# A change to a kernel

A Trainium2 kernel in raw Bass. Each change is traced through the code before it is run; then its result is given, and at the end why.

## The inputs

From the reference program:

~~~python
D_MODEL = 2048
BATCH = 1
SEQ = 256
DEPTH = 1
CHUNK = 64
PLE_DIM = 256
DN_HEADS = 16
DN_HEAD_DIM = 128
DN_WIDTH = DN_HEADS * DN_HEAD_DIM
SHORT_CONV = 4
CONV_CH = D_MODEL
CONV_KERNEL = 31
N_BRANCHES = 2
EPS = 1e-6
IN_SIZES = (3 * DN_WIDTH,
            DN_WIDTH,
            DN_HEADS,
            DN_HEADS,
            2 * CONV_CH,
            CONV_CH,
            N_BRANCHES * D_MODEL)
IN_COLS = sum(IN_SIZES)
N_HEADS = 16
QK_NOPE_DIM = 128
ROPE_DIM = 64
V_HEAD_DIM = 128
Q_LORA_RANK = 512
KV_LORA_RANK = 512
MLA_WIDTH = N_HEADS * V_HEAD_DIM
CONV_WIDTH = D_MODEL
CONV_K = 3
ROPE_THETA = 10000.0
RMS_EPS = 1e-6
BLOCK_Q = 128
IN_SPLIT = [
    Q_LORA_RANK,
    KV_LORA_RANK,
    ROPE_DIM,
    MLA_WIDTH,
    CONV_WIDTH,
    CONV_WIDTH,
    CONV_WIDTH,
    CONV_WIDTH,
    D_MODEL,
    D_MODEL,
]
IN_TOTAL = sum(IN_SPLIT)
_drawn_inputs = setup_inputs
def setup_inputs(seed=0):
    out = dict(first_inputs(seed))
    for name, value in second_inputs(seed + 1).items():
        if name != "x":
            out[name + "_2"] = value
    return out
def setup_inputs(seed=0):
    import zlib
    import numpy as np
    out = dict(_drawn_inputs(seed))
    spreads = {}
    factors = {'b_gate': 8.0,
     'b_dw': 2.892,
     'ln_b': 6.536,
     'pre_norm_g_2': 2.822,
     'q_a_norm_g_2': 8.0,
     'kv_a_norm_g_2': 8.0,
     'post_norm_g_2': 5.432}
    for name, (base, spread) in spreads.items():
        noise = np.random.default_rng([zlib.crc32(name.encode()), seed]).standard_normal(out[name].shape)
        drawn = base * np.exp(spread * noise) if base else spread * noise
        out[name] = __import__('jax').numpy.asarray(drawn.astype(out[name].dtype))
    for name, factor in factors.items():
        out[name] = (out[name] * factor).astype(out[name].dtype)
    return out
~~~

## The kernel

This version passes the check below. Parts that the changes do not touch are left out, as marked.

~~~python
from contextlib import ExitStack
import concourse.bass as bass
from concourse import mybir
ALU = mybir.AluOpType
ACT = mybir.ActivationFunctionType
AX = mybir.AxisListType
F32 = mybir.dt.float32
F32R = mybir.dt.float32r
I32 = mybir.dt.int32
P = 128
TOK = 256
TT = TOK // P
# ... lines 13 to 15 left out
NJ = D // NB
CT = NB // P
# ... lines 18 to 26 left out
HEADS, DK = 16, 128
SEQ_CHUNK = 64
GH = 4
TAPS = 31
LEVELS = 5
NCH = TOK // SEQ_CHUNK
SCAN = 2 * (NCH - 1)
SHORT = 4
# ... lines 35 to 63 left out
N_ROWS = R_SC + 3 * SHORT
SQ_X, SQ_LN, SQ_MIX, SQ_PLE, SQ_X2, SQ_OUT = range(1, 7)
RSTD_X, RSTD_LN, RSTD_MIX, RSTD_PLE, RSTD_X2, RSTD_QA, RSTD_KV, RSTD_OUT = range(1, 9)
OP_HT, OP_X1, OP_H2, OP_LAT = 0, NJ, 2 * NJ, 3 * NJ
OP_M, OP_ATTN, OP_Y = 0, NJ, 2 * NJ
ROWS_X = 2 * TT
ROWS_PLE = ROWS_X + TT * NJ
TANH_ZB, TANH_Z, TANH_PLE, TANH_ZC, TANH_ZM = 0, NJ, 2 * NJ, 3 * NJ, 4 * NJ
MASK_IDENT, MASK_TRI, MASK_LVL, MASK_CAUSAL = range(1, 5)
# ... lines 73 to 79 stand in the diff
        self.kn, self.hn, self.bn = len(halves), sum(n for n, _ in halves), blocks
def plan():
    full = (2, HALF)
    order = [
        ("BA", 1, [(1, KT * 2 * HEADS)], 0),
# ... lines 85 to 115 left out
        self.eng, self.sem, self.n = eng, sem, 0
    def inc(self, ins):
        ins.then_inc(self.sem, 1)
        self.n += 1
    def wait(self, lag=0):
# ... lines 121 to 134 left out
def build_layer(nc, t, out):
# ... lines 136 to 138 left out
    def sem(name):
        if name not in sems:
            sems[name] = ctx.enter_context(nc.semaphore(name))
        return sems[name]
# ... lines 143 to 160 left out
    with ctx:
# ... lines 162 to 172 left out
        ones_mean = sb("ones_mean", [P, P])
# ... lines 174 to 186 left out
        with ExitStack() as st:
# ... lines 188 to 210 left out
                crow = sb("crow", [N_ROWS, D], F32, st2)
                crow2 = sb("crow2", [N_ROWS2, P], F32, st2)
            y = s1("y", [P, KT, TOK])
            szT = s1("szT", [P, KT, TOK])
            lnsq = s1("lnsq", [P, CT, TOK])
# ... lines 216 to 221 stand in the diff
            praw = s1("praw", [P, TT, NB])
            cpad = s1("cpad", [P, GH, SHORT - 1 + TOK])
            cy = s1("cy", [P, GH, TOK])
            cth = s1("cth", [P, TT, NB])
            qtok, qd = s1("qtok", [P, TT, GH, DK]), s1("qd", [P, TT, GH, DK])
            ktok, kb = s1("ktok", [P, TT, GH, DK]), s1("kb", [P, TT, GH, DK])
            kbe, ke = s1("kbe", [P, TT, GH, DK]), s1("ke", [P, TT, GH, DK])
            vb = s1("vb", [P, TT, GH, DK])
            sz = s1("sz", [P, TT, GH, DK])
            wq4 = s1("wq4", [P, 3, GH, SHORT])
# ... lines 232 to 242 left out
            state = s1("state", [P, GH, DK])
# ... lines 244 to 293 left out
        X = ctx.enter_context(nc.psum_tensor("aux", [P, 4, NB], F32))
        landed = [sem(f"raw_landed{i}") for i in range(RAW)]
        hi_ready, lo_ready, w_used = sem("hi_ready"), sem("lo_ready"), sem("w_used")
        acc_free = [sem("acc0_free"), sem("acc1_free")]
        def used(ph, hl, i=0):
# ... lines 299 to 386 left out
        def _(pool):
# ... lines 388 to 408 left out
            c.link(g.memset(ones_mean[:], 1.0 / D))
# ... lines 410 to 429 left out
            def rsqrt(dst, src, scale, ready, value, post=None):
                pool.wait_ge(ready, value)
                n = src.shape[-1]
                c.link(g.tensor_scalar(dst, src, scale, EPS, ALU.mult, ALU.add))
                c.link(g.tensor_tensor(dst, dst, neg_half[:, 0:1].to_broadcast([P, n]), ALU.pow))
# ... lines 435 to 437 left out
            rsqrt(stat[:, 2:4], stat[:, 0:2], 1.0 / D, sem("square_ready"), SQ_X)
# ... lines 439 to 446 left out
            bias(0)
            c.restart()
            with pool.Fori(0, PH["GLU"].iters) as i:
                gates_out(i)
# ... lines 451 to 456 stand in the diff
                g.tensor_tensor(lnt[:], lnt[:], szT[:, CT * q:CT * (q + 1)], ALU.mult).then_inc(sem("ln_out"), 1)
# ... lines 458 to 463 stand in the diff
                pool.wait_ge(sem("qk_square"), i * 2 + (n + 1))
                c.step()
                c.link(g.tensor_scalar(dcol[:, dst], dcol[:, src], 0.25, EPS, ALU.mult, ALU.add))
                c.link(g.tensor_tensor(dcol[:, dst], dcol[:, dst], neg_half[:, 0:1].to_broadcast([P, TT, GH]), ALU.pow))
                c.link(g.tensor_scalar(dcol[:, dst], dcol[:, dst], post, None, ALU.mult))
            def columns_q(i):
                heads = bass.ds(i * GH, GH)
                inverse_norm(i, 0, 8, 0, 0.5 * DK ** -0.5)
# ... lines 472 to 477 left out
            def columns_k(i, first):
                heads = bass.ds(i * GH, GH)
                inverse_norm(i, 2, 9, 1, 0.5)
                if not first:
# ... lines 482 to 485 left out
            def delta_norm(d):
                pool.wait_ge(sem("o_square"), d + 1)
                c.step()
                c.link(g.tensor_scalar(dcol[:, 10], dcol[:, 11], 1.0 / DK, EPS, ALU.mult, ALU.add))
                c.link(g.tensor_tensor(dcol[:, 10], dcol[:, 10], neg_half[:, 0:1].to_broadcast([P, TT, GH]), ALU.pow))
# ... lines 491 to 539 left out
            for j in range(NJ):
# ... lines 541 to 543 left out
                if j == 1:
                    rsqrt(stat[:, 6:8], stat[:, 4:6], 1.0 / D, sem("square_ready"), SQ_MIX)
            rsqrt(stat[:, 10:12], stat[:, 8:10], 0.25 / D, sem("square_ready"), SQ_PLE, post=0.5)
            rsqrt(stat[:, 14:16], stat[:, 12:14], 1.0 / D, sem("square_ready"), SQ_X2)
# ... lines 548 to 580 left out
            rsqrt(stat[:, 62:64], stat[:, 60:62], 1.0 / D, sem("square_ready"), SQ_OUT)
        @block.scalar
        def _(act):
            c = Chain(act, sem("act_order"))
            A = nc.scalar.activation
            def split(h, i=0, hn=0, kn=0):
# ... lines 587 to 591 left out
                nc.scalar.copy(w_hi[:, h % HL, 0:n], raw[:, k % RAW, x * HALF:x * HALF + n]).then_inc(hi_ready, 1)
            def ahead(ph, hl, i=0):
                split(ph.h0 + hl + LEAD, i, ph.hn, ph.kn)
            def sig(ins, name, value):
                ins.then_inc(sem(name), 1)
                act.wait_ge(sem(name), value)
# ... lines 598 to 612 left out
            def stationary_hi(dst, kt, bank, scale_col, tr_sem, tr_value, hi_sem, hi_value):
                act.wait_ge(tr_sem, tr_value)
                c.inc(A(dst[:, kt], X[:, bank, 0:TOK], ACT.Copy, scale=scale_col[0]))
                sig(A(dst[:, kt + 1], X[:, bank, TOK:2 * TOK], ACT.Copy, scale=scale_col[1]), hi_sem, hi_value)
# ... lines 617 to 643 left out
            def upad_copy(value):
                act.wait_ge(sem("uT_tr"), value)
                c.inc(nc.scalar.copy(upad[:, 0:2, TAPS - 1:], X[:, 0].rearrange("p (a b) -> p a b", a=2)))
                sig(nc.scalar.copy(upad[:, 2:4, TAPS - 1:], X[:, 1].rearrange("p (a b) -> p a b", a=2)), "upad_ready", value)
            def gate_tanh(kind, tile, ph, bl, i, value):
                act.wait_ge(acc_free[kind], freed(ph, bl, i))
                sig(A(tile[:], tile[:], ACT.Tanh, scale=0.5), f"gate{kind}_ready", value)
# ... lines 651 to 657 left out
            with act.Fori(0, ph.iters) as i:
                for hl in range(ph.hn):
                    ahead(ph, hl, i)
                    if hl == 3:
                        act.wait_ge(sem("conv_done"), i + 1)
# ... lines 663 to 672 left out
            for hl in range(ph.hn):
                ahead(ph, hl)
                if hl == 3:
                    act.wait_ge(sem("conv_done"), NJ)
# ... lines 677 to 685 left out
            def szT_copy(i, bl):
                act.wait_ge(sem("zT_tr"), i * 2 + (bl + 1))
                for q in range(2):
                    dst = szT[:, bass.ds(i * (2 * CT) + (bl * CT + 2 * q), 2)]
                    sig(A(dst, X[:, 2 + q].rearrange("p (a b) -> p a b", a=2), ACT.Copy, scale=0.25),
# ... lines 691 to 701 left out
            def own(ph, hl, i, first):
                for n, (evac, _, pad, (_, conv_end), silu, back) in enumerate(OWN):
                    if hl == back + 1 and n < 2:
                        dst = (qtok, ktok)[n]
                        act.wait_ge(sem("tok_tr"), i * 3 + (n + 1))
                        if not first:
# ... lines 708 to 730 stand in the diff
                act.wait_ge(sem("tok_tr"), i * 3 + 3)
                act.wait_ge(sem("cols_ready"), i + 1)
                for x in range(TT):
                    for h in range(GH):
                        ins = A(vb[:, x, h], X[:, 2 + x, h * DK:(h + 1) * DK], ACT.Copy, scale=dcol[:, 6, x, h:h + 1])
# ... lines 736 to 738 left out
            def z_tanh(ph, i):
                half_tanh(cth, 1, used(ph, 31, i), "tanh_ready")
            def bank_copies(dst, banks, tr, dv, name, per=2, at=0):
                for x in range(TT):
                    act.wait_ge(sem(tr), dv(per, at + x + 1))
                    sig(nc.scalar.copy(dst[:, x].rearrange("p h d -> p (h d)"), X[:, banks[x]]), name, dv(per, at + x + 1))
            def delta(hl, dv):
                if hl == 1:
                    bank_copies(kT, (0, 1), "kT_tr", dv, "kT_ready")
                if hl == 2:
                    for x in range(TT):
                        act.wait_ge(sem("decay_done"), dv(2, x + 1))
                        sig(A(decT[:, x].rearrange("p h i -> p (h i)"), X[:, x], ACT.Exp), "decT_ready", dv(2, x + 1))
# ... lines 752 to 758 left out
                if hl in (18, 20, 22, 24):
                    n = (hl - 18) // 2
                    x, rows = n // 2, slice(n % 2 * SEQ_CHUNK, (n % 2 + 1) * SEQ_CHUNK)
                    act.wait_ge(sem("o_done"), dv(4, n + 1))
                    sig(nc.scalar.copy(otok[rows, x].rearrange("p h d -> p (h d)"), X[rows, 1]), "o_ready", dv(4, n + 1))
                if hl == 25:
                    sig(A(xs[:].rearrange("p t h d -> p (t h d)"), otok[:].rearrange("p t h d -> p (t h d)"), ACT.Square), "o_sq", dv(2, 1))
                if hl == 27:
                    act.wait_ge(sem("o_rstd"), dv(1, 1))
                    for x in range(TT):
                        for h in range(GH):
                            ins = A(otok[:, x, h], otok[:, x, h], ACT.Copy, scale=dcol[:, 10, x, h:h + 1])
# ... lines 771 to 777 stand in the diff
                            "oT_hi", dv(2, q + 1))
            ph = PH["QKVZ"]
            def ln_values(q):
                act.wait_ge(sem("ln_norm"), q + 1)
                if q:
                    act.wait_ge(sem("ln_lo"), q)
                for a in range(CT):
                    kt = CT * q + a
                    c.inc(A(lnt[:, a], y[:, kt], ACT.Tanh, scale=lnh[:, kt, 0:1], bias=lnh[:, kt, 1:2]))
                for a in range(CT):
                    kt = CT * q + a
                    ins = A(lnsq[:, a], y[:, kt], ACT.Identity, scale=pc[:, kt, R_LNG:R_LNG + 1], bias=pc[:, kt, R_LNB:R_LNB + 1])
                    if a < CT - 1:
                        c.inc(ins)
                    else:
                        sig(ins, "ln_value", q + 1)
# ... lines 794 to 801 stand in the diff
                    sig(A(lnsq[:].rearrange("p a b -> p (a b)"), y[:, CT * q:CT * (q + 1)].rearrange("p a b -> p (a b)"), ACT.Square), "ln_sq", q + 1)
                if hl in (14, 18, 22, 26):
                    ln_values((hl - 14) // 4)
                if hl in (16, 20, 24, 28):
                    q = (hl - 16) // 4
# ... lines 807 to 809 left out
                    sig(nc.scalar.copy(luh[:].rearrange("p a b -> p (a b)"), lnt[:].rearrange("p a b -> p (a b)")), "ln_hi", q + 1)
# ... lines 811 to 828 left out
            def transposed_hi(banks, dst, tr, tr_value, name, value, scale):
                act.wait_ge(sem(tr), tr_value)
                for q in range(2):
                    sig(A(dst(q), X[:, banks[q]].rearrange("p (a b) -> p a b", a=2), ACT.Copy, scale=scale), name, value - 1 + q)
# ... lines 833 to 843 left out
            def evac_square(dst, ssq, scratch, ph, bl, i):
                s = (ph.b0 + bl) % 2
                act.wait_ge(w_used, used(ph, 8 * bl + 7, i))
                for x in range(TT):
                    c.link(nc.scalar.copy(dst(x), acc[:, s, x]))
                for x in range(TT):
                    A(scratch(x), dst(x), ACT.Square, accum_out=ssq(x)).then_inc(acc_free[s], 1)
                act.wait_ge(acc_free[s], freed(ph, bl, i))
            act.wait_ge(sem("p_tr"), 1)
            sig(nc.scalar.copy(pTh[:].rearrange("p a b -> p (a b)"), X[:, 2]), "p_hi", 1)
# ... lines 854 to 866 left out
            for hl in range(ph.hn):
                ahead(ph, hl)
                if hl % 2:
                    act.wait_ge(w_used, used(ph, hl))
                    for s in range(2):
                        for x in range(TT):
                            nc.scalar.copy(e[:, x, (hl - 1 + s) * NB:(hl + s) * NB], acc[:, s, x]).then_inc(acc_free[s], 1)
# ... lines 874 to 930 left out
            def heads_evac(dst, bl, i, n=NB):
                act.wait_ge(w_used, used(ph, 2 * bl + 1, i))
                for x in range(TT):
                    nc.scalar.copy(dst(x), acc[:, bl % 2, x, 0:n]).then_inc(acc_free[bl % 2], 1)
# ... lines 935 to 938 left out
            with act.Fori(0, ph.iters) as i:
                for hl in range(ph.hn):
# ... lines 941 to 960 left out
                    if hl == 16:
                        act.wait_ge(w_used, used(ph, 15, i))
                        for x in range(TT):
                            nc.scalar.copy(cg[:, x], acc[:, 0, x]).then_inc(acc_free[0], 1)
# ... lines 965 to 1019 left out
        def _(dve):
# ... lines 1021 to 1023 left out
            def sig(ins, name, value):
                ins.then_inc(sem(name), 1)
                dve.wait_ge(sem(name), value)
            def split(h, i=0, hn=0):
# ... lines 1028 to 1031 left out
                V.tensor_tensor(w_lo[:, h % HL, 0:n], raw[:, k % RAW, x * HALF:x * HALF + n],
                                w_hi[:, h % HL, 0:n].bitcast(F32), ALU.subtract).then_inc(lo_ready, 1)
# ... lines 1034 to 1037 left out
            def rep(ap, n):
                return ap.unsqueeze(1).to_broadcast([P, n, ap.shape[1]])
            th = lambda tile: tile[:].rearrange("p t h d -> p (t h) d")
            col = lambda k: dcol[:, k].rearrange("p t h -> p (t h)")
            flat = lambda tile: tile[:].rearrange("p a b -> p (a b)")
            banks = lambda b: X[:, b:b + 2].rearrange("p b (h d) -> p (b h) d", h=GH)
            def gated(dst, tanh, s, done, free):
                dve.wait_ge(w_used, done)
                for x in range(TT):
                    V.scalar_tensor_tensor(dst(x), tanh(x), 1.0, acc[:, s, x], ALU.add, ALU.mult).then_inc(acc_free[s], 1)
# ... lines 1048 to 1053 left out
            dve.sem_inc(sem("conv_done"), 1)
            dve.wait_ge(sem("row_sq"), ROWS_X)
            sig(V.tensor_tensor(stat[:, 0:2], stat[:, 40:42], stat[:, 42:44], ALU.add), "square_ready", SQ_X)
# ... lines 1057 to 1119 left out
            def gate_bias(kind, ph, bl, i, value):
                dve.wait_ge(sem("bias_landed"), 32 * value)
                dve.wait_ge(w_used, used(ph, 8 * bl + 7, i))
                for x in range(TT):
                    V.tensor_tensor((gtA, gtB)[kind][:, x], acc[:, kind, x], bgt[:, kind, :], ALU.add).then_inc(acc_free[kind], 1)
# ... lines 1125 to 1143 left out
            with dve.Fori(0, ph.iters) as i:
# ... lines 1145 to 1158 left out
                dve.sem_inc(sem("conv_done"), 1)
# ... lines 1160 to 1175 left out
            dve.sem_inc(sem("conv_done"), 1)
# ... lines 1177 to 1182 left out
            with dve.Fori(0, ph.iters) as i:
# ... lines 1184 to 1193 left out
                dve.sem_inc(sem("conv_done"), 1)
# ... lines 1195 to 1197 left out
            def own(ph, hl, i):
                if hl == 0:
                    for n in range(3):
                        c.link(V.tensor_copy(wq4[:, n], pc[:, bass.ds(i * GH, GH), R_SC + SHORT * n:R_SC + SHORT * (n + 1)]))
                for n, (_, _, _, (conv, conv_end), silu, back) in enumerate(OWN):
                    if hl == conv:
                        dve.wait_ge(sem("cpad_ready"), i * 3 + (n + 1))
                    if conv <= hl <= conv_end:
                        steps, m = [(k, h) for k in range(SHORT) for h in range(GH)], conv_end - conv + 1
                        for k, h in steps[16 * (hl - conv) // m:16 * (hl - conv + 1) // m]:
                            c.wait(GH - 1)
                            win, w = cpad[:, h, k:k + TOK], wq4[:, n, h, k:k + 1]
                            if k == 0:
                                c.inc(V.tensor_scalar(cy[:, h], win, w, None, ALU.mult))
                            else:
                                c.inc(V.scalar_tensor_tensor(cy[:, h], win, w, cy[:, h], ALU.mult, ALU.add))
                    if hl == conv_end:
                        c.wait()
# ... lines 1216 to 1230 stand in the diff
                dve.wait_ge(sem("tanh_ready"), i + (TANH_Z + 1))
                gated(lambda x: sz[:, x].rearrange("p h d -> p (h d)"), lambda x: cth[:, x], 1, used(ph, 31, i), freed(ph, 3, i))
            def delta(hl, dv):
                if hl == 0:
                    sig(V.tensor_tensor(th(gm), rep(tri_incl[:], TC2), over(col(7), P), ALU.mult), "gm_ready", dv(1, 1))
                if hl == 2:
                    c.link(V.tensor_tensor(th(qtok), th(qtok), over(col(0), DK), ALU.mult))
                    sig(V.tensor_tensor(th(qd), th(qtok), over(col(1), DK), ALU.mult), "q_scaled", dv(1, 1))
                if hl == 8:
                    c.inc(V.tensor_tensor(th(kbe), th(ktok), over(col(4), DK), ALU.mult))
                if hl == 10:
                    sig(V.tensor_tensor(th(ke), th(ktok), over(col(5), DK), ALU.mult), "k_scaled", dv(1, 1))
# ... lines 1243 to 1246 left out
                if hl == 3:
# ... lines 1248 to 1250 left out
                    c.inc(V.tensor_tensor(th(decT), th(decT), rep(tri_incl[:], TC2), ALU.mult))
                    c.link(V.tensor_tensor(th(xs), th(bf), rep(m1u[:], TC2), ALU.mult))
                    sig(V.tensor_tensor(th(uinv), rep(ident[:], TC2), th(xs), ALU.subtract), "uinv_ready", dv(1, 1))
# ... lines 1254 to 1259 left out
                for l in range(LEVELS):
                    if hl == 6 + 2 * l:
                        dve.wait_ge(sem("lx_done"), dv(LEVELS, l + 1))
                        sig(V.tensor_tensor(th(xs), banks(0), rep(lvl[:, l, :], TC2), ALU.mult), "xs_ready", dv(LEVELS, l + 1))
                    if hl == 7 + 2 * l:
# ... lines 1265 to 1269 left out
                        ins = V.tensor_tensor(late(uinv[:]), late(uinv[:]), late(bank4(0)), ALU.subtract)
                        if l < LEVELS - 1:
                            c.inc(ins)
                            ins = V.tensor_tensor(early(tinv[:]), early(tinv[:]), early(bank4(2)), ALU.subtract)
                        sig(ins, "inv_ready", dv(LEVELS, l + 1))
                        c.wait()
                for n in range(NCH):
                    x, rows = n // 2, slice(n % 2 * SEQ_CHUNK, (n % 2 + 1) * SEQ_CHUNK)
                    if hl == 17 + 2 * n and n:
                        dve.wait_ge(sem("scan_done"), dv(SCAN, 2 * n))
                        v = us[rows, x].rearrange("p h d -> p (h d)")
                        sig(V.tensor_tensor(v, v, X[rows, 0], ALU.subtract), "scan_ready", dv(SCAN, 2 * n))
                    if hl == 18 + 2 * n and n < NCH - 1:
# ... lines 1283 to 1285 left out
                        else:
                            for h in range(GH):
                                ins = V.scalar_tensor_tensor(state[:, h], state[:, h], degl[:, x, n % 2, h:h + 1],
                                                             X[:, 0, h * DK:(h + 1) * DK], ALU.mult, ALU.add)
                                if h < GH - 1:
                                    c.inc(ins)
                            sig(ins, "scan_ready", dv(SCAN, 2 * n + 1))
                            c.wait()
                if hl == 25:
                    dve.wait_ge(sem("o_sq"), dv(2, 1))
                    sig(V.tensor_reduce(col(11), th(xs), AX.X, ALU.add), "o_square", dv(1, 1))
# ... lines 1297 to 1303 stand in the diff
                                                   oh[:, 2 * q:2 * q + 2].bitcast(F32), ALU.mult, ALU.subtract), "oT_lo", dv(2, q + 1))
            dve.wait_ge(sem("gate_out"), 32 * NJ)
            c.link(V.memset(cpad[:, :, 0:SHORT - 1], 0.0))
            dve.sem_inc(sem("conv4_done"), 1)
            q4 = lambda tile, q: tile[:, CT * q:CT * (q + 1)]
# ... lines 1309 to 1331 stand in the diff
                    sig(V.scalar_tensor_tensor(lnt[:], lnt[:], 1.0, lnsq[:], ALU.add, ALU.mult), "ln_silu", q + 1)
                if hl in (17, 21, 25, 29):
                    q = (hl - 17) // 4
                    dve.wait_ge(sem("ln_hi"), q + 1)
                    sig(V.tensor_tensor(lul[:], lnt[:], luh[:].bitcast(F32), ALU.subtract), "ln_lo", q + 1)
# ... lines 1337 to 1359 left out
            def merge(i, bl):
# ... lines 1361 to 1363 left out
                sig(V.tensor_tensor(mtmp, mtmp, gy[:, :, bass.ds(i * (2 * NB) + bl * NB, NB)], ALU.add), "m_ready", i * 2 + (OP_M + bl + 1))
            def merged_lo(hi, lo, i, bl, base):
                for q in range(2):
                    dve.wait_ge(sem("m_hi"), i * 4 + (2 * (base + bl) + q + 1))
                    kt = bass.ds(i * (2 * CT) + (CT * bl + 2 * q), 2)
                    sig(V.scalar_tensor_tensor(lo[:, kt], X[:, q].rearrange("p (a b) -> p a b", a=2), 0.5,
                                               hi[:, kt].bitcast(F32), ALU.mult, ALU.subtract), "m_lo", i * 4 + (2 * (base + bl) + q + 1))
# ... lines 1371 to 1382 left out
            sig(V.tensor_tensor(flat(pTl), X[:, 2], flat(pTh).bitcast(F32), ALU.subtract), "p_lo", 1)
# ... lines 1384 to 1389 left out
            sig(V.tensor_reduce(stat[:, 4:6], squares(16), AX.X, ALU.add), "square_ready", SQ_MIX)
# ... lines 1391 to 1426 left out
            sig(V.tensor_reduce(stat[:, 8:10], squares(24), AX.X, ALU.add), "square_ready", SQ_PLE)
# ... lines 1428 to 1435 left out
            sig(V.tensor_reduce(stat[:, 12:14], squares(32), AX.X, ALU.add), "square_ready", SQ_X2)
# ... lines 1437 to 1587 left out
            sig(V.tensor_reduce(stat[:, 60:62], squares(52), AX.X, ALU.add), "square_ready", SQ_OUT)
# ... lines 1589 to 1598 left out
        def _(pe):
            T = nc.tensor
# ... lines 1601 to 1618 left out
            def narrow(ph, ops, n, bank):
                pe.wait_ge(lo_ready, LO_CREDIT + ph.h0 + 1)
                for x in range(TT):
                    for kt in range(KT):
                        for m, (a, w) in enumerate(((ops[0], w_hi), (ops[0], w_lo), (ops[1], w_hi))):
                            ins = T.matmul(X[:, bank, x * n:(x + 1) * n], a[:, kt, x * P:(x + 1) * P],
# ... lines 1625 to 1627 left out
            def channels_first(src, bank):
                for a in range(CT):
                    for x in range(TT):
                        ins = T.transpose(X[:, bank + a // 2, (a % 2) * TOK + x * P:(a % 2) * TOK + (x + 1) * P],
                                          src(x, a), ident[:])
                return ins
            def cols(tile):
                return lambda x, a: tile[:, x, a * P:(a + 1) * P]
# ... lines 1636 to 1638 left out
            for kt in range(KT):
                T.transpose(X[:, kt // 8, kt % 8 * N_ROWS:(kt % 8 + 1) * N_ROWS], crow[:, kt * P:(kt + 1) * P], ident[0:N_ROWS, 0:N_ROWS])
            T.transpose(X[:, 2, 0:N_ROWS2], crow2[:], ident[0:N_ROWS2, 0:N_ROWS2]).then_inc(sem("rows_tr"), 1)
            pe.wait_ge(sem("xn_ready"), TT)
            pe.wait_ge(sem("prep_ready"), PREP_PC)
            for m in range(KT // 2):
                if m >= 4:
                    pe.wait_ge(sem("op_lo"), 2 * OP_HT + m - 3)
                for a in range(2):
                    for x in range(TT):
                        ins = T.transpose(X[:, m % 4, a * TOK + x * P:a * TOK + (x + 1) * P], xt[:, x, (2 * m + a) * P:(2 * m + a + 1) * P], ident[:])
# ... lines 1650 to 1652 left out
            def log_decays():
                pe.wait_ge(sem("mask_ready"), MASK_TRI)
                pe.wait_ge(sem("prep_ready"), PREP_GLOG)
                for x in range(TT):
                    T.matmul(X[:, 3, 64 + x * HEADS:64 + (x + 1) * HEADS], tri_incl[:], glog[:, x], start=True, stop=True)
                    T.matmul(X[:, 3, 96 + x * HEADS:96 + (x + 1) * HEADS], same[:], glog[:, x], start=True, stop=True)
                    for n in range(2):
                        at = 128 + (2 * x + n) * HEADS
                        ins = T.matmul(X[:, 3, at:at + HEADS], half_ones[:, n, :], glog[:, x], start=True, stop=True)
                ins.then_inc(sem("gc_done"), 1)
            def u_transposed(ph, i):
                pe.wait_ge(acc_free[1], freed(ph, -1, i))
                channels_first(cols(u), 0).then_inc(sem("uT_tr"), 1)
# ... lines 1666 to 1682 left out
            with pe.Fori(0, ph.iters) as i:
                for hl in range(ph.hn):
                    model_half(ph, hl, i, r1)
                    if hl in (9, 15):
                        bl = hl // 15
                        pe.wait_ge(acc_free[bl], freed(ph, bl, i))
                        channels_first(cols(sz0), 2).then_inc(sem("zT_tr"), 1)
            ph = PH["QKVZ"]
            def own(ph, hl, i):
# ... lines 1692 to 1703 stand in the diff
                        ins.then_inc(sem("tok_tr"), 1)
            PAIRS = [(x, h) for x in range(TT) for h in range(GH)]
            def per_head(bank, lhsT, rhs):
                for x, h in PAIRS:
                    ins = T.matmul(X[:, bank + x, h * P:(h + 1) * P], lhsT[:, x, h], rhs[:, x, h], start=True, stop=True)
                return ins
            def per_head_tr(bank, src, name=None):
                for x, h in PAIRS:
                    ins = T.transpose(X[:, bank + x, h * P:(h + 1) * P], src[:, x, h], ident[:])
# ... lines 1713 to 1715 left out
            def delta(hl, dv, i=None):
# ... lines 1717 to 1721 left out
                if hl == 1:
                    pe.wait_ge(sem("kT_ready"), dv(2, 2))
                    pe.wait_ge(sem("gm_ready"), dv(1, 1))
                    for x in range(TT):
                        T.matmul(X[:, x], strict_lo[:], gm[:, x].rearrange("p h i -> p (h i)"), start=True, stop=True).then_inc(sem("decay_done"), 1)
# ... lines 1727 to 1757 left out
                if hl == 15:
                    pe.wait_ge(sem("inv_ready"), dv(LEVELS, LEVELS))
                    pe.wait_ge(sem("k_scaled"), dv(1, 1))
                    for x, h in PAIRS:
                        ins = T.matmul(X[:, x, h * P:(h + 1) * P], uinv[:, x, h], vb[:, x, h], start=True, stop=True)
                        if h == GH - 1:
                            ins.then_inc(sem("uw_done"), 1)
                    for x, h in PAIRS:
                        ins = T.matmul(X[:, 2 + x, h * P:(h + 1) * P], kbe[:, x, h], uinv[:, x, h], start=True, stop=True)
                        if h == GH - 1:
                            ins.then_inc(sem("uw_done"), 1)
                for n in range(NCH):
                    x, rows = n // 2, slice(n % 2 * SEQ_CHUNK, (n % 2 + 1) * SEQ_CHUNK)
                    hs = [slice(h * DK, (h + 1) * DK) for h in range(GH)]
                    if hl == 16 + 2 * n and n:
                        pe.wait_ge(sem("scan_ready"), dv(SCAN, 2 * n - 1))
                        for h in range(GH):
                            ins = T.matmul(X[:, 0, hs[h]], wT[:, x, h], state[:, h], start=True, stop=True)
                        ins.then_inc(sem("scan_done"), 1)
                    if hl == 17 + 2 * n:
                        if n == 0:
                            pe.wait_ge(sem("uw_ready"), dv(4, 4))
                        else:
                            pe.wait_ge(sem("scan_ready"), dv(SCAN, 2 * n))
                            pe.wait_ge(sem("o_ready"), dv(NCH, n))
                        for h in range(GH):
                            if n:
                                T.matmul(X[:, 1, hs[h]], qdT[:, x, h], state[:, h], start=True, stop=False)
                            ins = T.matmul(X[:, 1, hs[h]], qkT[:, x, h], us[:, x, h], start=n == 0, stop=True)
                        ins.then_inc(sem("o_done"), 1)
                        if n < NCH - 1:
# ... lines 1789 to 1795 stand in the diff
                model_half(ph, hl, 0, r1)
                if hl == 1:
                    pe.wait_ge(sem("conv_done"), NJ + 3)
# ... lines 1799 to 1813 stand in the diff
                    ins.then_inc(sem("rstd_rows"), 1)
                own(ph, hl, 0)
            with pe.Fori(1, NJ) as i:
                dv = lambda per, n: i * per + (n - per)
                for hl in range(ph.hn):
                    model_half(ph, hl, i, r1)
                    if hl == 9:
# ... lines 1821 to 1826 stand in the diff
            dv = lambda per, n: (NJ - 1) * per + n
            for hl in range(ph.hn):
                if hl < 8:
                    pe.wait_ge(sem(f"operand_landed{hl // 2}"), 32)
# ... lines 1831 to 1833 left out
            with pe.Fori(0, ph.iters) as i:
                for hl in range(ph.hn):
# ... lines 1836 to 1838 left out
                    if hl in (9, 15):
                        pe.wait_ge(sem("m_ready"), i * 2 + (OP_M + hl // 15 + 1))
                        channels_first(cols(mtmp), 0).then_inc(sem("m_tr"), 1)
            pe.wait_ge(sem("p_landed"), 16)
            for a in range(PLE // P):
                for x in range(TT):
                    ins = T.transpose(X[:, 2, a * TOK + x * P:a * TOK + (x + 1) * P], ptok[:, x, a * P:(a + 1) * P], ident[:])
# ... lines 1846 to 1853 left out
            for hl in range(ph.hn):
                n, kt = divmod(hl, 2)
                pe.wait_ge(lo_ready, LO_CREDIT + ph.h0 + hl + 1)
                for s in range(2):
                    if kt == 0:
                        pe.wait_ge(acc_free[s], 2 * ((ph.b0 + 2 * n + s) // 2))
                    for x in range(TT):
                        for m, (a, w) in enumerate(((pTh, w_hi), (pTh, w_lo), (pTl, w_hi))):
                            ins = T.matmul(acc[:, s, x], a[:, kt, x * P:(x + 1) * P], w[:, (ph.h0 + hl) % HL, s * NB:(s + 1) * NB],
                                           start=kt == 0 and m == 0, stop=kt == 1 and m == 2)
                ins.then_inc(w_used, 1)
            def operand(tile, base):
                for j in range(NJ):
# ... lines 1867 to 1869 left out
                    channels_first(lambda x, a: tile[:, x, j * NB + a * P:j * NB + (a + 1) * P], 2 * (j % 2)).then_inc(sem("op_tr"), 1)
# ... lines 1871 to 1882 left out
            for hl in range(ph.hn):
                model_half(ph, hl, 0, r2)
                if hl == 2:
                    pe.wait_ge(sem("kr_ready"), 1)
                    for x in range(TT):
                        ins = T.transpose(X[:, 3, x * P:(x + 1) * P], qr[:, x, 0:2].rearrange("p a n -> p (a n)"), ident[:])
                    ins.then_inc(sem("kr_tr"), 1)
                if hl == 3:
                    pe.wait_ge(sem("op_ready"), OP_LAT - OP_X1 + 1)
                    channels_first(cols(qa_t), 0).then_inc(sem("op_tr"), 1)
            pe.wait_ge(sem("op_ready"), OP_LAT - OP_X1 + 2)
            pe.wait_ge(sem("krT_ready"), 1)
            channels_first(cols(kva_t), 2).then_inc(sem("op_tr"), 1)
# ... lines 1896 to 1898 left out
            with pe.Fori(0, ph.iters) as i:
                for hl in range(ph.hn):
# ... lines 1901 to 1953 left out
                    if hl == 25:
                        pe.wait_ge(acc_free[1], freed(ph, 5, i))
                        channels_first(cols(cg), 0).then_inc(sem("u2_tr"), 1)
                    if hl == 39:
                        pe.wait_ge(acc_free[1], freed(ph, 7, i))
                        channels_first(cols(zs), 2).then_inc(sem("bz_tr"), 1)
            ph = PH["FZ"]
            with pe.Fori(0, ph.iters) as i:
                for hl in range(ph.hn):
                    model_half(ph, hl, i, r2)
                    if hl in (10, 15):
                        bl = hl // 15
                        pe.wait_ge(sem("m_ready"), i * 2 + (OP_ATTN + bl + 1))
                        channels_first(cols(oin[:, bl]), 0).then_inc(sem("m_tr"), 1)
# ... lines 1968 to 1977 left out
            with pe.Fori(0, ph.iters) as i:
                for hl in range(ph.hn):
# ... lines 1980 to 1982 left out
                    if hl in (9, 15):
                        pe.wait_ge(sem("m_ready"), i * 2 + (OP_Y + hl // 15 + 1))
                        channels_first(cols(thz), 0).then_inc(sem("m_tr"), 1)
# ... lines 1986 to 2004 left out
~~~

## The check

Each version is built for the chip and then run in the instruction-level simulator with its race detector on. The run must end, and the outputs must be finite and agree with the reference within bounds. A version can fail by a data race, a semaphore race, a deadlock, NaN or inf, wrong values, a read of memory that it has not written, or a refusal by the build. The simulator fills memory that was never written with NaN and refuses most reads of bytes that still belong to an earlier tile. The race detector takes semaphore waits and drains, with what follows from them, as order. Queue order serves between TensorE's matmuls and transposes, except in the row-tile case below; on another engine it does not order a compute instruction's write after an earlier compute instruction's read, whatever the distance. It also counts as data races, when nothing orders them, two engines on one PSUM bank and 32-partition quadrant, reads included; two matmuls from different row tiles of one tiling mode into one bank and quadrant; and two Pool instructions in which different Q7 cores both read or both write the same 16 partitions, the cores being counted from each operand's start partition. A wait on an engine's compute instruction covers its earlier compute instructions. Most reads of SBUF or PSUM bytes last written under another tensor's name are refused, padding included.

## Change 1, to the kernel above

~~~diff
--- before.py
+++ after.py
@@ -73,7 +73,8 @@
 PREP_ANGLE, PREP_PC, PREP_BA, PREP_GLOG, PREP_KEND = range(1, 6)
 TABLE_SIN, TABLE_SOFTPLUS, TABLE_EXP = range(1, 4)
 R2_QA, R2_KV, R2_DN, N_ROWS2 = 0, 4, 8, 9
-OWN = ((8, 9, 10, (11, 14), 15, 16), (17, 18, 19, (20, 22), 23, 23), (24, 25, 26, (27, 29), 30, 30))
+OWN = ((8, 9, 10, (11, 14), 15, 16), (16, 18, 19, (20, 22), 23, 24), (24, 25, 26, (27, 29), 30, 31))
+OWN_BANKS = (2, 2, 0)
 class Phase:
     def __init__(self, k0, h0, b0, iters, halves, blocks):
         self.k0, self.h0, self.b0, self.iters = k0, h0, b0, iters
@@ -216,6 +217,7 @@
             lnt = s1("lnt", [P, CT, TOK])
             luh, lul = s1("luh", [P, CT, TOK], F32R), s1("lul", [P, CT, TOK], F32R)
             var = s1("var", [P, TT])
+            rows = s1("rows", [P, TOK])
             rdiag = s1("rdiag", [P, TT, P])
         with ExitStack() as st:
             s1 = lambda n, shape, dt=F32: sb(n, shape, dt, st)
@@ -451,6 +453,12 @@
                 pool.wait_ge(sem("gate_out"), 32 * i + 32)
                 bias(i + 1)
             gates_out(3)
+            q4 = lambda q: y[:, CT * q:CT * (q + 1)]
+            row4 = rows[:].unsqueeze(1).to_broadcast([P, CT, TOK])
+            pool.wait_ge(sem("rows_ready"), 1)
+            pool.wait_ge(sem("conv_done"), NJ + 3)
+            for q in range(NJ):
+                g.tensor_tensor(q4(q), q4(q), row4, ALU.subtract).then_inc(sem("ln_centered"), 1)
             rsqrt(var[:], var[:], 1.0, sem("square_ready"), SQ_LN)
             def ln_out(q):
                 pool.wait_ge(sem("ln_silu"), q + 1)
@@ -458,6 +466,10 @@
                 pool.wait_ge(sem("ln_lo"), q + 1)
                 for n, tile in ((0, luh), (1, lul)):
                     pool.dma_start(uT_dram[n, q], tile[:].rearrange("p a b -> p (a b)")).then_inc(sem("uT_out"), 16)
+            pool.wait_ge(sem("rows_ready"), 2)
+            pool.wait_ge(sem("ln_centered"), NJ)
+            for q in range(NJ):
+                g.tensor_tensor(q4(q), q4(q), row4, ALU.mult).then_inc(sem("ln_norm"), 1)
             for q in range(NJ):
                 ln_out(q)
             def inverse_norm(i, dst, src, n, post):
@@ -708,23 +720,26 @@
                             act.wait_ge(sem(("qT_tr", "kT_tr")[n]), i * 2)
                         c.inc(nc.scalar.copy(dst[:, 0].rearrange("p h d -> p (h d)"), X[:, 2]))
                         sig(nc.scalar.copy(dst[:, 1].rearrange("p h d -> p (h d)"), X[:, 3]), "tok_ready", i * 2 + (n + 1))
-                        sig(A(cth[:].rearrange("p t n -> p (t n)"), dst[:].rearrange("p t h d -> p (t h d)"), ACT.Square),
+                        sig(A(cy[:].rearrange("p h n -> p (h n)"), dst[:].rearrange("p t h d -> p (t h d)"), ACT.Square),
                             "qk_sq", i * 2 + (n + 1))
                 for n, (evac, _, pad, (_, conv_end), silu, back) in enumerate(OWN):
                     if hl == evac:
                         if n or not first:
-                            act.wait_ge(sem("tok_tr"), i * 3 + n)
+                            act.wait_ge(sem("ch_tr"), i * 3 + n)
                         act.wait_ge(w_used, used(ph, 8 * n + 7, i))
                         for x in range(TT):
                             nc.scalar.copy(praw[:, x], acc[:, n % 2, x]).then_inc(acc_free[n % 2], 1)
                     if hl == pad:
                         act.wait_ge(sem("ch_tr"), i * 3 + (n + 1))
                         act.wait_ge(sem("conv4_done"), i * 3 + (n + 1))
-                        c.inc(nc.scalar.copy(cpad[:, 0:2, SHORT - 1:], X[:, 2].rearrange("p (a b) -> p a b", a=2)))
-                        sig(nc.scalar.copy(cpad[:, 2:4, SHORT - 1:], X[:, 3].rearrange("p (a b) -> p a b", a=2)),
+                        b = OWN_BANKS[n]
+                        c.inc(nc.scalar.copy(cpad[:, 0:2, SHORT - 1:], X[:, b].rearrange("p (a b) -> p a b", a=2)))
+                        sig(nc.scalar.copy(cpad[:, 2:4, SHORT - 1:], X[:, b + 1].rearrange("p (a b) -> p a b", a=2)),
                             "cpad_ready", i * 3 + (n + 1))
-                    if hl == (silu if n == 0 else conv_end):
+                    if hl == silu:
                         act.wait_ge(sem("conv4_done"), i * 3 + (n + 2))
+                        if n or not first:
+                            act.wait_ge(sem("tok_tr"), i * 3 + n)
                         sig(A(cth[:].rearrange("p t n -> p (t n)"), cy[:].rearrange("p h n -> p (h n)"), ACT.Tanh, scale=0.5),
                             "cth_ready", i * 3 + (n + 1))
             def values(i):
@@ -771,7 +786,7 @@
                             if (x, h) != (TT - 1, GH - 1):
                                 c.inc(ins)
                     sig(ins, "o_sq", dv(2, 2))
-                if hl == 29:
+                if hl == 30:
                     act.wait_ge(sem("oT_tr"), dv(1, 1))
                     for q in range(2):
                         sig(A(oh[:, 2 * q:2 * q + 2], X[:, q].rearrange("p (a b) -> p a b", a=2), ACT.Copy, scale=pc2[:, R2_DN:R2_DN + 1]),
@@ -794,8 +809,15 @@
             for hl in range(ph.hn):
                 ahead(ph, hl)
                 own(ph, hl, 0, True)
-                if 3 <= hl < 3 + NJ:
-                    q = hl - 3
+                if hl == 2:
+                    act.wait_ge(sem("mean_done"), 1)
+                    sig(nc.scalar.copy(rows[:], X[:, 0, 0:TOK]), "rows_ready", 1)
+                if hl == 11:
+                    act.wait_ge(sem("rstd_rows"), 1)
+                    act.wait_ge(sem("ln_centered"), NJ)
+                    sig(nc.scalar.copy(rows[:], X[:, 1, 0:TOK]), "rows_ready", 2)
+                if 4 <= hl < 4 + NJ:
+                    q = hl - 4
                     act.wait_ge(sem("ln_centered"), q + 1)
                     if q:
                         act.wait_ge(sem("ln_sq_used"), q)
@@ -1216,15 +1238,14 @@
                         dve.sem_inc(sem("conv4_done"), 1)
                     if hl == silu:
                         dve.wait_ge(sem("cth_ready"), i * 3 + (n + 1))
-                        sig(V.scalar_tensor_tensor(flat(praw), flat(cth), 1.0, flat(cy), ALU.add, ALU.mult), "s_ready", i * 3 + (n + 1))
+                        sig(V.scalar_tensor_tensor(flat(cth), flat(cth), 1.0, flat(cy), ALU.add, ALU.mult), "s_ready", i * 3 + (n + 1))
                     if hl == back + 2 and n < 2:
                         dve.wait_ge(sem("qk_sq"), i * 2 + (n + 1))
-                        sig(V.tensor_reduce(col(8 + n), cth[:].rearrange("p t (h d) -> p (t h) d", h=GH), AX.X, ALU.add),
+                        sig(V.tensor_reduce(col(8 + n), cy[:].rearrange("p a n -> p (a n)").rearrange("p (m d) -> p m d", d=DK), AX.X, ALU.add),
                             "qk_square", i * 2 + (n + 1))
-                if hl == 30:
+                if hl == 31:
                     dve.wait_ge(sem("cols_ready"), i + 1)
                     c.link(V.tensor_tensor(th(ktok), th(ktok), over(col(2), DK), ALU.mult))
-                if hl == 31:
                     c.link(V.tensor_tensor(th(kb), th(ktok), over(col(3), DK), ALU.mult))
                     dve.sem_inc(sem("kb_ready"), 1)
             def z_silu(ph, i):
@@ -1297,7 +1318,7 @@
                 if hl == 28:
                     dve.wait_ge(sem("o_sq"), dv(2, 2))
                     sig(V.tensor_tensor(th(otok), th(otok), th(sz), ALU.mult), "o_gated", dv(1, 1))
-                if hl == 29:
+                if hl == 30:
                     for q in range(2):
                         dve.wait_ge(sem("oT_hi"), dv(2, q + 1))
                         sig(V.scalar_tensor_tensor(ol[:, 2 * q:2 * q + 2], X[:, q].rearrange("p (a b) -> p a b", a=2), pc2[:, R2_DN:R2_DN + 1],
@@ -1309,23 +1330,15 @@
             for hl in range(ph.hn):
                 ahead(ph, hl)
                 own(ph, hl, 0)
-                if 2 <= hl < 2 + NJ:
-                    q = hl - 2
-                    dve.wait_ge(sem("mean_done"), 1)
-                    sig(V.tensor_tensor(q4(y, q), q4(y, q), rep(X[:, 0, 0:TOK], CT), ALU.subtract), "ln_centered", q + 1)
-                if hl == 7:
+                if hl == 8:
                     dve.wait_ge(sem("ln_sq_used"), NJ)
                     sig(V.tensor_copy(var[:], X[:, 1:1 + TT, 0]), "square_ready", SQ_LN)
-                if hl == 8:
+                if hl == 9:
                     dve.wait_ge(sem("rstd_ready"), RSTD_LN)
                     for x in range(TT):
                         c.inc(V.tensor_scalar(rdiag[:, x], ident[:], var[:, x:x + 1], float(D), ALU.mult, ALU.mult))
                     c.wait()
                     dve.sem_inc(sem("rdiag_ready"), 1)
-                if 10 <= hl < 10 + NJ:
-                    q = hl - 10
-                    dve.wait_ge(sem("rstd_rows"), 1)
-                    sig(V.tensor_tensor(q4(y, q), q4(y, q), rep(X[:, 1, 0:TOK], CT), ALU.mult), "ln_norm", q + 1)
                 if hl in (15, 19, 23, 27):
                     q = (hl - 15) // 4
                     dve.wait_ge(sem("ln_value"), q + 1)
@@ -1692,12 +1705,12 @@
                 for n, (_, to_channels, _, _, _, back) in enumerate(OWN):
                     if hl == to_channels:
                         pe.wait_ge(acc_free[n % 2], freed(ph, n, i))
-                        if n:
-                            pe.wait_ge(sem("tok_ready"), i * 2 + n)
-                        channels_first(cols(praw), 2).then_inc(sem("ch_tr"), 1)
+                        if n == 1:
+                            pe.wait_ge(sem("tok_ready"), i * 2 + 1)
+                        channels_first(cols(praw), OWN_BANKS[n]).then_inc(sem("ch_tr"), 1)
                     if hl == back:
                         pe.wait_ge(sem("s_ready"), i * 3 + (n + 1))
-                        pf = praw[:].rearrange("p a b -> p (a b)")
+                        pf = cth[:].rearrange("p a b -> p (a b)")
                         for x in range(TT):
                             for h in range(GH):
                                 ins = T.transpose(X[:, 2 + x, h * DK:(h + 1) * DK], pf[:, h * TOK + x * P:h * TOK + (x + 1) * P], ident[:])
@@ -1789,7 +1802,7 @@
                             for h in range(GH):
                                 ins = T.matmul(X[:, 0, hs[h]], ke[rows, x, h], us[rows, x, h], start=True, stop=True)
                             ins.then_inc(sem("scan_done"), 1)
-                if hl == 28:
+                if hl == 29:
                     pe.wait_ge(sem("o_gated"), dv(1, 1))
                     channels_first(lambda x, a: otok[:, x, a], 0).then_inc(sem("oT_tr"), 1)
             for hl in range(ph.hn):
@@ -1799,15 +1812,15 @@
                     for kt in range(KT):
                         ins = T.matmul(X[:, 0, 0:TOK], ones_mean[:], y[:, kt], start=kt == 0, stop=kt == KT - 1)
                     ins.then_inc(sem("mean_done"), 1)
-                if 3 <= hl < 3 + NJ:
-                    q = hl - 3
+                if 4 <= hl < 4 + NJ:
+                    q = hl - 4
                     pe.wait_ge(sem("ln_sq"), q + 1)
                     for x in range(TT):
                         for a in range(CT):
                             ins = T.matmul(X[:, 1 + x, 0:1], lnsq[:, a, x * P:(x + 1) * P], ones_mean[:, 0:1],
                                            start=q == 0 and a == 0, stop=q == NJ - 1 and a == CT - 1)
                     ins.then_inc(sem("ln_sq_used"), 1)
-                if hl == 9:
+                if hl == 10:
                     pe.wait_ge(sem("rdiag_ready"), 1)
                     for x in range(TT):
                         ins = T.matmul(X[:, 1, x * P:(x + 1) * P], ones_mean[:], rdiag[:, x], start=True, stop=True)
@@ -1821,6 +1834,8 @@
                         pe.wait_ge(sem("inv_ready"), dv(LEVELS, 2))
                     if hl == 16:
                         pe.wait_ge(sem("uw_ready"), dv(4, 4))
+                    if hl == 25:
+                        pe.wait_ge(sem("o_ready"), dv(NCH, NCH))
                     own(ph, hl, i)
                     delta(hl, dv, i)
             ph = PH["YB"]
~~~

### Trace

Step 1. Hunks in order.
- `OWN`: n=1 becomes (16,18,19,(20,22),23,24) and n=2 ends in 31. `OWN_BANKS=(2,2,0)` is new.
- `rows` [P,256] is new in SBUF, 1 KiB per partition.
- Pool: centering (`ln_centered`) and scaling (`ln_norm`) of `y` move here, behind `rows_ready` 1 and 2.
- ACT: Square goes to `cy`. `praw` reuse waits `ch_tr`. Padding reads banks b, b+1. The silu tanh waits `tok_tr`. The oT copy moves to half 30. New `rows` copies sit at halves 2 and 11, and the LN squares move to 4..7.
- DVE: silu is written in place in `cth`, and the q/k reduce reads `cy`. The ktok and kb scaling both sit at 31. oT_lo moves to 30, the `var` copy to 8 and rdiag to 9. The centering and scaling blocks are removed.
- PE: channel banks come from `OWN_BANKS`, and token transposes read `cth`. oT moves to 29, the LN sums to 4..7 and the rstd rows to 10. An `o_ready` wait is added at 25.

Step 2. Pool on `y`. The subtract waits `rows_ready` 1. ACT raises that after `mean_done`, so PE's mean reads of `y` are over. It also waits `conv_done` NJ+3. The operands are SBUF fp32, and `row4` is [P,4,256] like `q4(q)`, so they are legal for Pool. The multiply waits `rows_ready` 2, raised by ACT at half 11. That is after its squares at 4..7 have read `y`, each closed by a `sig`. ACT's rewrite of `rows` waits `ln_centered` 4, so the subtracts have finished reading it. These moves hold.

Step 3. Is there a wait cycle in the LN chain? The order is mean (PE, 1), rows (ACT, 2), centered (Pool), squares and sums (4..7), var (DVE, 8), rsqrt (Pool), rdiag (DVE, 9), rows matmul (PE, 10), rows copy (ACT, 11), ln_norm (Pool), tanh (ACT, 14). Each wait points backwards, and Pool issues the rsqrt before waiting for `rows_ready` 2. No cycle appears.

Step 4. `cy` as Square scratch. ACT writes it at half 17 after `tok_tr` 1, which PE raises after `s_ready` 1, so DVE's silu read is over. DVE reduces at 18 behind `qk_sq`, and convolution n=1 rewrites `cy` at 20. For n=1 the halves are 25, 26 and 27. The view is 1024 = 8 × 128 elements, matching `col(8+n)`. Closed.

Step 5. `cth` in place. Tanh n=1 (half 23) waits `tok_tr` 3i+1, and n=2 (half 30) waits 3i+2. For n=0 past the first trip the wait is 3i. `praw` is now read only by `channels_first`, and evac n waits `ch_tr` 3i+n. `z_tanh` overwrites `cth` after `used(ph, 31, i)`, while PE reads `cth` at half 31 after that half's matmuls. A preceding `values(i)`, which waits `tok_tr` 3i+3, would cover it, but the calls are in left-out lines. That point stays open.

Step 6. Banks 0 and 1 for n=2, middle trip. At 25 PE waits `o_ready` dv(4,4), so ACT's last bank 1 read is over. Bank 0's last DVE read ended with `scan_ready` dv(6,6), awaited by PE at 23. ACT reads banks 0 and 1 at 26. PE rewrites them at 29 behind `o_gated`, which follows ACT's `o_sq` at 27, later than 26. ACT and DVE read oT at 30, DVE waiting for `oT_hi`. On the first trip, the `acc_free` wait at 25 covers ACT's bank 1 read at 11, since the evac at 24 is later on ACT. Closed.

Step 7. Banks 2 and 3 within one trip. Channels n=1 at 18 waits `tok_ready` 2i+1, so the token copies at 17 are done. Tokens n=1 at 24 wait `s_ready`, downstream of the padding read at 19. Tokens n=2 at 31 wait `s_ready` 3i+3, downstream of ACT's half 30 and so of its copies at 25. Closed.

Step 8. Banks 2 and 3 on the first trip, beside LN. The sums go to `X[:, 1 + x, 0:1]`, banks 1 and 2. The reader is DVE at half 8:
`sig(V.tensor_copy(var[:], X[:, 1:1 + TT, 0]), "square_ready", SQ_LN)`.
The next PE writer of bank 2 is half 9: `channels_first(cols(praw), OWN_BANKS[n])` with n=0, banks 2 and 3. Its first transpose writes columns 0..127 of bank 2, the summed column 0 included. What makes PE wait for the DVE copy?

In the first-trip PE loop, `own(ph, hl, 0)` comes last in each half. Before the change, `if hl == 9: pe.wait_ge(sem("rdiag_ready"), 1)` stood ahead of it in the same half. DVE raises `rdiag_ready` after the `var` copy, so that wait ordered the read before the transposes. It now stands at half 10, after half 9's `own`.

Step 9. Can another wait at or before PE's half 9 stand in?
- `acc_free[0]` to `freed(ph, 0, 0)`: raised by ACT's evac at half 8. ACT waited `w_used` for half 7 there. Its earlier waits in this phase, `ln_centered` (Pool) and `ln_sq_used` (PE) among them, do not follow the DVE copy.
- `tok_ready` applies only to n=1.
- `lo_ready` for half 9: DVE calls `ahead(ph, hl)` at the top of each half, splitting half hl+LEAD. With LEAD at least 1, half 9's split is issued no later than the top of half 8, before the copy. LEAD's value is left out. Splits that run past the phase's end (`hn`, `kn`) fit a positive lead.
- `ln_sq_used` comes from PE itself and only releases the copy.
- `square_ready` SQ_LN is awaited by Pool's rsqrt, whose result reaches PE through `rdiag_ready`, now too late.

No path is left. VectorE's read and TensorE's write meet in bank 2, all quadrants. The Trainium skill's PSUM page says such a pair on one bank and quadrant is not arbitrated and must be guarded by a semaphore. If the transpose lands first, the variance is also wrong.

Step 10. Remaining places. The rstd rows at PE half 10 write bank 1 after `rdiag_ready`, which follows the copy. In the last delta, half 30 must exist in YB. Its length is left out, though the old code already reached 29. `rows` adds 1 KiB, and the total cannot be formed.

Step 11. The strongest finding is the unordered pair on bank 2 in the first QKVZ trip: DVE's `var` copy at half 8 against PE's channel transposes at half 9. It rests on queue positions and the absence of any wait path, so the detector should report it whatever the timing. Possible wrong variance ranks behind it, and the open `z_tanh` point would be of the same kind. The forecast is a data race.

Verdict before the run: it fails with a data race (chance of passing: 8 in 100).

### Result

The version failed with a data race.

~~~text
PsumBankConflict: PSUM bank conflict (core 0): PE WRITE(aux) and the earlier DVE READ(aux) both use PSUM bank 6, partitions 0-31, and nothing orders them: the earlier instruction is DVE instruction #761 and engine PE is only synchronized with DVE instructions through #758.
Prior Instruction I-5682 : DVE TensorCopy wait:S[ln_sq_used]>=4 out=[dt.float32@var_set:[[2, 128], [1, 2]]] in=[dt.float32@aux_set+512:[[2048, 128], [512, 2]]]  update:S[square_ready]++1
Current Instruction I-9600 :  PE Matmult wait:S[acc0_free]>=22 out=[dt.float32@aux_set+1024:[[2048, 128], [1, 128]]] in=[dt.float32@ident_set:[[128, 128], [1, 128]], dt.float32@praw_set:[[1024, 128], [1, 128]]] start_tensor_calc=True stop_tensor_calc=True is_transpose=True tile_size=(128, 128) tile_position=(0, 0) 
  Fil
~~~

## Trying a fix

Steps 8 and 9 found it. DVE #761 is the `var` copy of half 8 (`ln_sq_used` at 4); the PE write at `aux_set+1024` is half 9's channel transpose into `X` bank 2, PSUM bank 6. PE needs the copy's `square_ready` first. Step 5's open `z_tanh` overwrite of `cth` gets its `tok_tr` wait too.

~~~diff
--- before.py
+++ after.py
@@ -753,4 +753,5 @@
                 sig(ins, "vb_ready", i + 1)
             def z_tanh(ph, i):
+                act.wait_ge(sem("tok_tr"), i * 3 + 3)
                 half_tanh(cth, 1, used(ph, 31, i), "tanh_ready")
             def bank_copies(dst, banks, tr, dv, name, per=2, at=0):
@@ -1821,4 +1822,6 @@
                                            start=q == 0 and a == 0, stop=q == NJ - 1 and a == CT - 1)
                     ins.then_inc(sem("ln_sq_used"), 1)
+                if hl == 9:
+                    pe.wait_ge(sem("square_ready"), SQ_LN)
                 if hl == 10:
                     pe.wait_ge(sem("rdiag_ready"), 1)
~~~

PE now waits at half 9, ahead of `own`, for the DVE copy of half 8, whose own wait asks for PE's sums of half 7, and no cycle forms. The `tok_tr` wait asks for PE's half 31, whose matmuls `z_tanh` already needs. No space is added. What remains is a second fault hidden by the first, above all in left-out lines: the length of YB for the delta's half 30, or users of `cth` and the banks. That keeps some doubt. Chance of passing: 72 in 100.

The patched version passed the check.

The run confirms that the `square_ready` wait, which stands before half 9's `own`, orders the bank 2 pair, and the check found nothing else; the patched version was not run on a chip. This wait cures the fault. It gives up only PE's freedom to start half 9's `own` before the copy. The `tok_tr` wait rests on left-out `z_tanh` calls and was not tested alone; where `values(i)` comes first, it is redundant.

## Why change 1 failed

The rule is that a TensorE write and another engine's read of one PSUM bank and 32-partition quadrant must be ordered. It comes from the check and from the Trainium skill's PSUM page. Before the change, `if hl == 9: pe.wait_ge(sem("rdiag_ready"), 1)` stood ahead of `own(ph, hl, 0)` and gave that order.

On a chip. The skill page says the hardware does not arbitrate, and a colliding read mostly returns wrong data.

The trace in hindsight. The forecast was right. Steps 8 and 9 decided it: step 8 found the wait moved past the transposes, and step 9 ruled out the substitutes. Step 9 leaned on the left-out value of LEAD, and the message's #758 supports its conclusion. The open doubts were the left-out `z_tanh` order in step 5, and the length of YB and the space in step 10. The patched version keeps the change's half 30 and its `rows` tensor and passed, so the check met no fault there. It adds a wait in `z_tanh`, so its pass does not show whether that point was a fault without it. The wrong variance that step 9 named as a possible result was not shown by the failing run, which reported the bank conflict. The patched version is protected from it, because PE waits for the copy before the n=0 transposes.

To carry over. When a semaphore wait moves to a later step of an engine's program, list the PSUM writes that it used to precede. For each bank and 32-partition quadrant they touch, find what still orders the other engines' earlier reads and writes before them.
